# A change to a kernel

A Trainium2 kernel in Tile. Each change is traced through the code before it is run; then its result is given, and at the end why.

## The inputs

From the reference program:

~~~python
D_MODEL = 1024
BATCH = 1
SEQ = 256
DEPTH = 2
MLA_HEADS = 4
MLA_NOPE = 128
MLA_ROPE = 64
MLA_V = 128
MLA_Q_RANK = 384
MLA_KV_RANK = 256
ROPE_THETA = 10000.0
DIFF_HEADS = 4
DIFF_QK = 64
DIFF_V = 2 * DIFF_QK
MIX_WIDTH = MLA_HEADS * MLA_V + DIFF_HEADS * DIFF_V
IN_SIZES = (MLA_Q_RANK, MLA_KV_RANK, MLA_ROPE,
            DIFF_HEADS * 2 * DIFF_QK, DIFF_HEADS * 2 * DIFF_QK, DIFF_HEADS * DIFF_V)
IN_COLS = MLA_Q_RANK + MLA_KV_RANK + MLA_ROPE + 3 * DIFF_HEADS * 2 * DIFF_QK
NUM_BUCKETS = 32
MAX_DISTANCE = 128
D_FF_DENSE = 2816
N_EXPERTS = 8
TOP_K = 2
D_FF_EXPERT = 3584
N_DENSE = (DEPTH + 1) // 2
N_MOE = DEPTH // 2
DN_ALPHA = (2 * DEPTH) ** 0.25
DN_BETA = (8 * DEPTH) ** -0.25
BLOCK_Q = 128
kernel_name = "hybrid_mla_diffattn_deepnorm_moe"
_drawn_inputs = setup_inputs
def setup_inputs(seed: int = 0) -> dict:
    key = jax.random.key(seed)
    ks = jax.random.split(key, 24)
    def nrm(k, shape, scale):
        return jax.random.normal(k, shape, jnp.float32) * scale
    col_scale = jnp.concatenate([jnp.ones((IN_COLS - DIFF_HEADS * DIFF_V,), jnp.float32),
                                 jnp.full((DIFF_HEADS * DIFF_V,), DN_BETA, jnp.float32)])
    return {
        "x": nrm(ks[0], (BATCH, SEQ, D_MODEL), 1.0),
        "rel_bias": nrm(ks[1], (NUM_BUCKETS, DIFF_HEADS), 0.5),
        "w_in": nrm(ks[2], (DEPTH, D_MODEL, IN_COLS), D_MODEL ** -0.5) * col_scale,
        "mla_q_norm": 1.0 + nrm(ks[3], (DEPTH, MLA_Q_RANK), 0.02),
        "mla_kv_norm": 1.0 + nrm(ks[4], (DEPTH, MLA_KV_RANK), 0.02),
        "mla_w_uq": nrm(ks[5], (DEPTH, MLA_Q_RANK, MLA_HEADS * (MLA_NOPE + MLA_ROPE)), MLA_Q_RANK ** -0.5),
        "mla_w_uk": nrm(ks[6], (DEPTH, MLA_KV_RANK, MLA_HEADS * MLA_NOPE), MLA_KV_RANK ** -0.5),
        "mla_w_uv": nrm(ks[7], (DEPTH, MLA_KV_RANK, MLA_HEADS * MLA_V), MLA_KV_RANK ** -0.5 * DN_BETA),
        "diff_lambda": nrm(ks[8], (DEPTH, 4, DIFF_QK), 0.1),
        "diff_norm": 1.0 + nrm(ks[9], (DEPTH, DIFF_V), 0.02),
        "w_o": nrm(ks[10], (DEPTH, MIX_WIDTH, D_MODEL), MIX_WIDTH ** -0.5 * DN_BETA),
        "ln1_g": 1.0 + nrm(ks[11], (DEPTH, D_MODEL), 0.02),
        "ln1_b": nrm(ks[12], (DEPTH, D_MODEL), 0.02),
        "ln2_g": 1.0 + nrm(ks[13], (DEPTH, D_MODEL), 0.02),
        "ln2_b": nrm(ks[14], (DEPTH, D_MODEL), 0.02),
        "ffn_w_gate": nrm(ks[15], (N_DENSE, D_MODEL, D_FF_DENSE), D_MODEL ** -0.5 * DN_BETA),
        "ffn_w_up": nrm(ks[16], (N_DENSE, D_MODEL, D_FF_DENSE), D_MODEL ** -0.5 * DN_BETA),
        "ffn_w_down": nrm(ks[17], (N_DENSE, D_FF_DENSE, D_MODEL), D_FF_DENSE ** -0.5 * DN_BETA),
        "moe_router": nrm(ks[18], (N_MOE, D_MODEL, N_EXPERTS), D_MODEL ** -0.5),
        "moe_w_gate": nrm(ks[19], (N_MOE, N_EXPERTS, D_MODEL, D_FF_EXPERT), D_MODEL ** -0.5 * DN_BETA),
        "moe_w_up": nrm(ks[20], (N_MOE, N_EXPERTS, D_MODEL, D_FF_EXPERT), D_MODEL ** -0.5 * DN_BETA),
        "moe_w_down": nrm(ks[21], (N_MOE, N_EXPERTS, D_FF_EXPERT, D_MODEL), D_FF_EXPERT ** -0.5 * DN_BETA),
    }
def setup_inputs(seed=0):
    import zlib
    import numpy as np
    out = dict(_drawn_inputs(seed))
    spreads = {}
    factors = {'mla_q_norm': 8.0, 'mla_kv_norm': 8.0, 'diff_lambda': 4.604, 'diff_norm': 8.0}
    for name, (base, spread) in spreads.items():
        noise = np.random.default_rng([zlib.crc32(name.encode()), seed]).standard_normal(out[name].shape)
        drawn = base * np.exp(spread * noise) if base else spread * noise
        out[name] = __import__('jax').numpy.asarray(drawn.astype(out[name].dtype))
    for name, factor in factors.items():
        out[name] = (out[name] * factor).astype(out[name].dtype)
    return out
~~~

## The kernel

This version passes the check below. Parts that the changes do not touch are left out, as marked.

~~~python
import math
from contextlib import ExitStack, nullcontext
import numpy as np
import concourse.bass as bass
import concourse.bacc as bacc
import concourse.tile as tile
from concourse import mybir
from concourse.bass_utils import run_bass_kernel_spmd
from concourse.masks import make_identity
F32 = mybir.dt.float32
F32R = mybir.dt.float32r
BF16 = mybir.dt.bfloat16
I32 = mybir.dt.int32
AF = mybir.ActivationFunctionType
ALU = mybir.AluOpType
AX = mybir.AxisListType
PSUM = bass.MemoryType.PSUM
DRAM = bass.MemoryType.DRAM
P = 128
S = 256
D = 1024
KD = D // P
DEPTH = 2
HEADS = 4
NOPE, ROPE = 128, 64
QR, KVR = 384, 256
FF = 2816
E = 8
FE = 3584
RAW, RAW2 = 4, 2
ORDER = [3, 0, 1, 4, 5, 6, 7, 2]
BOUNDS = [32, 64, 96, 128, 160]
NBUCKET = 32
MAXDIST = 128
ALPHA = (2 * DEPTH) ** 0.25
NEG = -1.0e30
C_KV, C_KR, C_DQ, C_DK, C_DV = 384, 640, 704, 1216, 1728
_INS = ['x', 'rel_bias', 'w_in', 'mla_q_norm', 'mla_kv_norm', 'mla_w_uq', 'mla_w_uk', 'mla_w_uv',
# ... lines 39 to 57 left out
def bcast(ap, n=P):
    return bass.AP(tensor=ap.tensor, offset=ap.offset, ap=[[0, n]] + [list(d) for d in ap.ap])
class Route:
    def __init__(self, nc, a, pool, n_experts):
        self.nc, self.pool, self.n = nc, pool, n_experts
        gp, dve = nc.gpsimd, nc.vector
        self.rt = pool.tile([P, KD, E], F32, name="rt")
        self.rt_dram = a['moe_router'][0].rearrange("(k p) e -> p k e", p=P)
        self.iota = pool.tile([P, S], BF16, name="iota")
        gp.iota(self.iota, pattern=[[1, S]], base=0, channel_multiplier=0, allow_small_or_imprecise_dtypes=True)
        self.oh = pool.tile([P, 2, P], F32, name="oh")
    def fetch(self):
        self.nc.gpsimd.dma_start(self.rt, self.rt_dram)
    def logits(self, ps_pool, xT, ident, tmp):
        nc, gp, self.tmp = self.nc, self.nc.gpsimd, tmp
        dve, act, pe = nc.vector, nc.scalar, nc.tensor
        self.tri = tmp.tile([P, 2, P], BF16, name="tri")
# ... lines 75 to 77 left out
        self.low = tmp.tile([P, E, E], F32, name="low")
# ... lines 79 to 81 left out
        rh = tmp.tile([P, KD, E], F32R, name="rth")
        rl = tmp.tile([P, KD, E], F32R, name="rtl")
        act.activation(rh, self.rt, AF.Copy)
        dve.tensor_sub(rl, self.rt, rh.bitcast(F32))
        ps = ps_pool.tile([P, 512], F32, name="tr")
# ... lines 87 to 91 left out
        lt = tmp.tile([E, S], F32, name="lt")
        dve.tensor_copy(lt, ps[:E, :S])
        tp = ps_pool.tile([P, 512], F32, name="tr")
        for t in range(2):
            pe.transpose(tp[:, t * E:(t + 1) * E], lt[:, t * P:(t + 1) * P], ident[:E, :E])
        self.lg = tmp.tile([P, 2, E], F32, name="lg")
        dve.tensor_copy(self.lg.rearrange("p t e -> p (t e)"), tp[:, :2 * E])
    def choose(self):
        pool, dve, lg = self.pool, self.nc.vector, self.lg
        cmp = self.tmp.tile([P, 2, E, E], F32, name="cmp")
        eq = self.tmp.tile([P, 2, E, E], F32, name="eq")
        rank = self.tmp.tile([P, 2, E], F32, name="rank")
        self.maskf = pool.tile([P, 2, E], F32, name="maskf")
        self.maskb = pool.tile([P, 2, E], BF16, name="maskb")
# ... lines 106 to 116 left out
    def places(self, ps_pool):
        nc, pool, tri, maskb, lg = self.nc, self.pool, self.tri, self.maskb, self.lg
        dve, act, pe = nc.vector, nc.scalar, nc.tensor
        ps = ps_pool.tile([P, 512], F32, name="tr")
# ... lines 121 to 125 left out
        self.pos = pool.tile([P, 2, E], F32, name="pos")
        dve.tensor_copy(self.pos.rearrange("p t e -> p (t e)"), ps[:, :2 * E])
        kf = self.tmp.tile([P, E], F32, name="kf")
        self.kind = pool.tile([P, E], I32, name="kind")
# ... lines 130 to 134 left out
        nv = self.tmp.tile([P, 4], F32, name="nv")
        self.gate = gate = pool.tile([P, 2, E], F32, name="gate")
# ... lines 137 to 144 left out
    def kinds(self):
        return [self.nc.values_load(self.kind[0:1, e:e + 1], min_val=0, max_val=len(BOUNDS)) for e in range(self.n)]
def body(ctx, nc, tc, a, out, n_experts=E):
    sync, act, dve, pool, pe = nc.sync, nc.scalar, nc.vector, nc.gpsimd, nc.tensor
    const = ctx.enter_context(tc.tile_pool(name="const", bufs=1))
    raw = ctx.enter_context(tc.tile_pool(name="raw", bufs=RAW))
    dram = ctx.enter_context(tc.tile_pool(name="dram", bufs=1, space=DRAM))
    ident = const.tile([P, P], F32, name="ident")
    make_identity(nc, ident)
    neghalf = const.tile([P, 8], F32, name="neghalf")
    pool.memset(neghalf, -0.5)
    x_sb = const.tile([P, 2, D], F32, name="x_sb")
    def load(ap, src):
        sync.dma_start(ap, src)
        return ap
    def piece(src, parts=1):
        k, n = src.shape[1], src.shape[2]
        t = raw.tile([P, 4096], F32, name="piece")
        v = t[:, :k * n].rearrange("p (a b) -> p a b", b=n)
        for i in range(parts):
            ks = slice(i * k // parts, (i + 1) * k // parts)
            load(v[:, ks], src[:, ks])
        return v
    def rows(ap):
        return ap.rearrange("(k p) f -> p k f", p=P)
    ps_acc = ctx.enter_context(tc.tile_pool(name="ps_acc", bufs=4, space=PSUM))
    ps_mm = ctx.enter_context(tc.tile_pool(name="ps_mm", bufs=2, space=PSUM))
    ps_tr = ctx.enter_context(tc.tile_pool(name="ps_tr", bufs=2, space=PSUM))
    hd = const.tile([P, 2, 512], F32, name="hd")
    route = Route(nc, a, const, n_experts)
    attn = ExitStack()
    units = attn.enter_context(tc.tile_pool(name="units", bufs=1))
    pre = attn.enter_context(tc.tile_pool(name="pre", bufs=1))
    edge = ctx.enter_context(tc.tile_pool(name="edge", bufs=1, side="right"))
    with tc.tile_pool(name="split", bufs=4, side="right") as sp, \
            tc.tile_pool(name="work", bufs=1, side="right") as wk:
        for t in range(2):
            load(x_sb[:, t], a['x'][0, t * P:(t + 1) * P])
        rope = pre.tile([P, 2, 2, 32], F32, name="rope")
        buck = pre.tile([NBUCKET + 1, 2 * S], F32, name="cT0")
        relb = pre.tile([NBUCKET + 1, HEADS], F32, name="relb")
        lamp = pre.tile([P, DEPTH, 4, 64], F32, name="aT1")
        gq = pre.tile([P, DEPTH, 3], F32, name="gq")
        gkv = pre.tile([P, DEPTH, 2], F32, name="gkv")
        gd = pre.tile([P, DEPTH], F32, name="gd")
        bias = pre.tile([P, HEADS, S], F32, name="bias")
        mask = pre.tile([P, S], F32, name="mask")
        neglam = pre.tile([P, DEPTH], F32, name="neglam")
# ... lines 193 to 196 left out
        def small_operands():
            sync.dma_start(relb[:NBUCKET], a['rel_bias'])
            sync.dma_start(buck, a['c_bucket'])
            sync.dma_start(lamp, bcast(a['diff_lambda']))
            sync.dma_start(rope, a['c_rope'].rearrange("(t p) c d -> p t c d", p=P))
            with nc.allow_non_contiguous_dma(reason="a few hundred norm weights"):
                sync.dma_start(gq, a['mla_q_norm'].rearrange("l (k p) -> p l k", p=P))
                sync.dma_start(gkv, a['mla_kv_norm'].rearrange("l (k p) -> p l k", p=P))
                sync.dma_start(gd, a['diff_norm'].rearrange("l p -> p l"))
        def bias_tables():
            tabp = ps_tr.tile([P, 512], F32, name="tr")
            pe.matmul(tabp[:HEADS], relb, buck, start=True, stop=True)
            tab = pre.tile([HEADS, 2 * S], F32, name="cT1")
            dve.tensor_copy(tab, tabp[:HEADS])
            tabd = dram.tile([HEADS, 2 * S], F32, name="tabd")
            pool.dma_start(tabd, tab)
            shifted = pre.tile([P, HEADS, S], F32, name="aT0")
            pool.dma_start(shifted, bass.AP(tensor=tabd.tensor, offset=tabd.offset,
                                            ap=[[1, P], [2 * S, HEADS], [1, S]]))
            return shifted
        def bias_flipped(shifted):
            flip = pre.tile([P, P], F32, name="do")
# ... lines 219 to 221 left out
            for hp in range(2):
                fl = ps_tr.tile([P, 512], F32, name="tr")
# ... lines 224 to 226 left out
            lam = wk.tile([P, DEPTH, 2], F32, name="ss")
            lprod = pre.tile([P, DEPTH * 2, 64], F32, name="ropet")
# ... lines 229 to 238 left out
        def split_into(h, lo, src, after=None):
            hi = act.activation(h, src, AF.Copy)
            with tc.issue_after(after.ins) if after else nullcontext():
                return hi, dve.tensor_sub(lo, src, h.bitcast(F32))
        def split(src, after=None):
            k, n = src.shape[1], src.shape[2]
            h = sp.tile([P, 1024], F32R, name="wh")
            lo = sp.tile([P, 1024], F32R, name="wl")
            hv = h[:, :k * n].rearrange("p (a b) -> p a b", b=n)
            lv = lo[:, :k * n].rearrange("p (a b) -> p a b", b=n)
            split_into(hv, lv, src, after or (norm[-1] if norm else None))
            return hv, lv
        def edge_halves():
            e = edge.tile([P, 2048], F32, name="half")
            return e[:, :D], e[:, D:]
        def early_split(src, parts):
            pair = [p_.rearrange("p (a b) -> p a b", b=src.shape[2]).bitcast(F32R) for p_ in parts]
            split_into(*pair, src)
            return pair
        UNITS = ["qT", "kT", "v", "L0", "L1a", "L1b", "cq", "rk"]
        def unit(name):
            return units.tile([P, 1024], F32, name=name)
        def split_units(srcs):
            out_ = []
            for i, src in enumerate(srcs):
                pair = [unit(UNITS[2 * i + j])[:, :].rearrange("p (a b) -> p a b", b=src.shape[2]).bitcast(F32R)
                        for j in range(2)]
                split_into(*pair, src)
                out_.append(tuple(pair))
            return out_
        def mm3(ps, lt, rt, start, stop):
            pe.matmul(ps, lt[1], rt[0], start=start, stop=False)
            pe.matmul(ps, lt[0], rt[0], start=False, stop=False)
            pe.matmul(ps, lt[0], rt[1], start=False, stop=stop)
        def products(parts):
            for ps, lt, rt, start, stop in parts:
                pe.matmul(ps, lt[0], rt[0], start=start, stop=False)
                pe.matmul(ps, lt[0], rt[1], start=False, stop=False)
            for ps, lt, rt, start, stop in parts:
                pe.matmul(ps, lt[1], rt[0], start=False, stop=stop)
        def at(pair, *idx):
            return tuple(p[idx] for p in pair)
        ALL = slice(None)
        TS = [slice(t * P, (t + 1) * P) for t in range(2)]
        xT = [wk.tile([P, 2, KD, P], F32R, name=n) for n in ("xTh", "xTl")]
        mT = xT
        def to_xT(t, ps_pool=ps_tr, tag="tr"):
            for q in range(2):
                tp = ps_pool.tile([P, 512], F32, name=tag)
                for j in range(4):
                    k = 4 * q + j
                    pe.transpose(tp[:, j * P:(j + 1) * P], x_sb[:, t, k * P:(k + 1) * P], ident)
                last = split_into(*at(xT, ALL, t, slice(4 * q, 4 * q + 4)), tp.rearrange("p (k n) -> p k n", k=4))
            return last
        def power(dst, src, n):
            pool.tensor_tensor(dst, src, neghalf[:, :n], ALU.pow)
        def gain_bias(g, b, l):
            gt, bt = edge_halves()
            pool.dma_start(gt, bcast(a[g][l]))
            pool.dma_start(bt, bcast(a[b][l]))
            return gt, bt
        def layer_norm(t, gb, src):
            st = wk.tile([P, 2, 6], F32, name="st", bufs=2)
# ... lines 302 to 305 left out
            mv = wk.tile([P, 2], F32, name="mv", bufs=2)
            rs = wk.tile([P, 1], F32, name="rs", bufs=2)
# ... lines 308 to 316 left out
        def proj_T(pc, n, evac):
            for m in range(n):
                w = split(pc[:, :, m * P:(m + 1) * P])
                ps = ps_mm.tile([P, 512], F32, name="mm")
                for k in range(KD):
                    mm3(ps[:, :S], at(w, ALL, k), at(xT, ALL, ALL, k), k == 0, k == KD - 1)
                evac(m, ps[:, :S])
        def proj(pc, lT, kt, evac):
            ks, n = pc.shape[1], pc.shape[2]
            pss = [ps_acc.tile([P, 512], F32, name="acc") for _ in range(2)]
            for k0 in range(0, ks, 2):
                kn = min(2, ks - k0)
                w = split(pc[:, k0:k0 + kn])
                for k in range(k0, k0 + kn):
                    for t in range(2):
                        mm3(pss[t][:, :n], at(lT, ALL, t, kt + k), at(w, ALL, k - k0), k == 0, k == ks - 1)
            for t in range(2):
                evac(t, pss[t][:, :n])
        def bank(i):
            return ps_acc.tile([P, 512], F32, name="acc") if i // 2 % 2 else ps_mm.tile([P, 512], F32, name="mm")
        def copy_to(dst):
            return lambda i, ps: act.activation(dst[:, i], ps, AF.Copy)
        def out_proj(pss, lT, w, wk0, k, t, first, last):
            for hf in range(2):
                mm3(pss[t][hf], at(lT, ALL, t, k), at(w, ALL, wk0, slice(hf * 512, (hf + 1) * 512)), first, last)
        def mixer(l, begin):
# ... lines 343 to 348 left out
            pukv = raw.tile([P, 4096], F32, name="piece")
# ... lines 350 to 356 left out
            dv = pre.tile([P, 2, 512], F32, name="dv")
            slabs = [pdv[:, k:k + 2] for k in range(0, KD, 2)]
            ps = [ps_mm.tile([P, 512], F32, name="mm") for _ in range(2)]
            def values(t, k):
                return ps[t], at(xT, ALL, t, k), at(wdv[k // 2], ALL, k % 2), k == 0, k == KD - 1
# ... lines 362 to 378 left out
            cT = [pre.tile([P, 2, 5, P], F32, name=f"cT{j}").bitcast(F32R) for j in range(2)]
            cq = unit("cq")[:, :2 * QR].rearrange("p (t n) -> p t n", t=2)
            ck = pre.tile([P, 2, KVR], F32, name="ck")
            ss = wk.tile([P, 4], F32, name="ss")
# ... lines 383 to 385 left out
            def rotate(dst, src, t, n):
                c = rope[:, t, 0].unsqueeze(1).to_broadcast([P, n, 32])
                s = rope[:, t, 1].unsqueeze(1).to_broadcast([P, n, 32])
                tmp = pre.tile([P, 4, 2, 32], F32, name="ropet")
                sv = src.rearrange("p n (two d) -> p n two d", two=2)
                dv_ = dst.rearrange("p n (two d) -> p n two d", two=2)
                for hf in range(2):
                    dve.tensor_mul(dv_[:, :, hf], sv[:, :, hf], c)
                    dve.tensor_mul(tmp[:, :n, hf], sv[:, :, 1 - hf], s)
                dve.tensor_sub(dv_[:, :, 0], dv_[:, :, 0], tmp[:, :n, 0])
                dve.tensor_add(dv_[:, :, 1], dv_[:, :, 1], tmp[:, :n, 1])
            raw_c = [None] * 4
            def square_sum(i0, dst, n):
                def f(t, ps):
                    raw_c[i0 + t] = ps
                    act.activation(dst[:, t, :n], ps[:, :n], AF.Square, accum_out=ss[:, i0 + t:i0 + t + 1])
                return f
# ... lines 403 to 405 left out
            wuv = early_split(puv, [pre.tile([P, 1024], F32, name=f"aT{j}") for j in range(2)])
# ... lines 407 to 412 left out
            krr = pre.tile([P, 2, 2, 64], F32, name="qr")
            for t in range(2):
                dve.tensor_scalar(cq[:, t], raw_c[t], ss[:, t:t + 1], None, op0=ALU.mult)
                dve.tensor_scalar(ck[:, t, :KVR], raw_c[2 + t][:, :KVR], ss[:, 2 + t:3 + t], None, op0=ALU.mult)
                for j0, n, src, g in ((0, 3, cq, gq), (3, 2, ck, gkv)):
                    tp = ps_tr.tile([P, 512], F32, name="tr")
# ... lines 419 to 427 left out
                tp = ps_tr.tile([P, 512], F32, name="tr")
# ... lines 429 to 433 left out
            def transposed(src, dst, i):
                for kt in range(i + 1):
                    tp = ps_tr.tile([P, 512], F32, name="tr")
                    for h in range(HEADS):
                        pe.transpose(tp[:, h * P:(h + 1) * P], src[:, h, kt * P:(kt + 1) * P], ident)
                    act.activation(dst[kt][:, :, TS[i]], tp.rearrange("p (h n) -> p h n", h=HEADS), AF.Copy)
            def softmax(L):
                nm = wk.tile([P, 4], F32, name="nm", bufs=4)
                sm = wk.tile([P, 4], F32, name="sm", bufs=4)
                dve.tensor_reduce(nm, L, axis=AX.X, op=ALU.max, negate=True)
                for h in range(HEADS):
                    act.activation(L[:, h], L[:, h], AF.Exp, bias=nm[:, h:h + 1], accum_out=sm[:, h:h + 1])
                dve.reciprocal(sm, sm)
                return sm
            def query(h):
                w = split(puq[:, :, h * 192:h * 192 + P])
                ps = bank(h)
                for k in range(3):
                    mm3(ps[:, :S], at(w, ALL, k), at(cT, ALL, ALL, k), k == 0, k == 2)
                act.activation(qnT[:, h], ps[:, :S], AF.Copy)
            diff_L = []
            for i in range(2):
                kn = (i + 1) * P
                off = (1 - i) * P
                if i == 0:
                    L0 = unit("L0").rearrange("p (c h n) -> p c h n", c=2, h=HEADS)
                    L = [L0[:, c] for c in range(2)]
                else:
                    L = [unit(n).rearrange("p (h n) -> p h n", h=HEADS) for n in ("L1a", "L1b")]
# ... lines 463 to 493 left out
            wr = [sp.tile([P, 1024], F32R, name=n)[:, :768].rearrange("p (k h d) -> p k h d", k=3, h=HEADS)
# ... lines 495 to 498 left out
            for t in range(2):
                ps = ps_acc.tile([P, 512], F32, name="acc")
# ... lines 501 to 503 left out
                qr = pre.tile([P, HEADS, 64], F32, name="qr")
                rotate(qr, ps[:, :S].rearrange("p (h d) -> p h d", h=HEADS), t, HEADS)
                tp = ps_tr.tile([P, 512], F32, name="tr")
# ... lines 507 to 510 left out
            for h in range(HEADS):
                hs = slice(h * P, (h + 1) * P)
                ps = bank(h)
                for k in range(2):
                    mm3(ps[:, :S], at(wuk, ALL, k, hs), at(cT, ALL, ALL, 3 + k), k == 0, k == 1)
                act.activation(knT[:, h], ps[:, :S], AF.Copy)
            for t in range(2):
                ps = ps_acc.tile([P, 512], F32, name="acc")
                for k in range(2):
                    mm3(ps, at(cT, ALL, t, 3 + k), at(wuv, ALL, k), k == 0, k == 1)
                act.activation(v[:, t], ps, AF.Copy)
            aT = [pre.tile([P, HEADS, S], F32, name=f"aT{kt}") for kt in range(2)]
            for i in range(2):
                transposed(diff_L[i][0], aT, i)
                ps = ps_acc.tile([P, 512], F32, name="acc")
                for h in range(HEADS):
                    hs = slice(h * P, (h + 1) * P)
                    for kt in range(i + 1):
                        pe.matmul(ps[:, hs], aT[kt][:, h, TS[i]], dv[:, kt, hs], start=kt == 0, stop=kt == i)
                o = pre.tile([P, HEADS, P], F32, name="do")
                pv = ps.rearrange("p (h d) -> p h d", h=HEADS)
                sq = wk.tile([P, 4], F32, name="sq", bufs=2)
# ... lines 533 to 540 left out
                tp = ps_tr.tile([P, 512], F32, name="tr")
# ... lines 542 to 548 left out
            for i in range(2):
                kn = (i + 1) * P
                off = (1 - i) * P
                L = diff_L[i][1]
                pss = [ps_mm.tile([P, 512], F32, name="mm") for _ in range(2)]
                for hp in range(2):
                    os = [pss[hh][:, hp * S:hp * S + kn] for hh in range(2)]
                    for hh in range(2):
                        h = 2 * hp + hh
                        pe.matmul(os[hh], qnT[:, h, TS[i]], knT[:, h, :kn], start=True, stop=False)
                    for hh in range(2):
                        rs = slice(hh * 64, (hh + 1) * 64)
                        pe.matmul(os[hh], qrT[rs, hp, TS[i]], krT[rs, :kn], start=False, stop=True)
                for hh in range(2):
                    dve.scalar_tensor_tensor(
                        L.rearrange("p (hp hh) n -> p hh hp n", hh=2)[:, hh],
                        pss[hh].rearrange("p (h n) -> p h n", h=2)[:, :, :kn],
                        (NOPE + ROPE) ** -0.5, mask[:, off:off + kn].unsqueeze(1).to_broadcast([P, 2, kn]),
                        op0=ALU.mult, op1=ALU.add)
                sm = softmax(L)
                for h in range(HEADS):
                    dve.tensor_scalar(L[:, h], L[:, h], sm[:, h:h + 1], None, op0=ALU.mult)
                mla_L.append(L)
            gb = gain_bias('ln1_g', 'ln1_b', l)
            pss = [[ps_acc.tile([P, 512], F32, name="acc") for _ in range(2)] for _ in range(2)]
            def latent_values(i):
                ps = ps_mm.tile([P, 512], F32, name="mm")
                for h in range(HEADS):
                    hs = slice(h * P, (h + 1) * P)
                    for kt in range(i + 1):
                        pe.matmul(ps[:, hs], v[:, kt, hs], aT[kt][:, h, TS[i]], start=kt == 0, stop=kt == i)
                split_into(*at(mT, ALL, i, slice(0, 4)), ps.rearrange("p (h n) -> p h n", h=HEADS))
            for k in range(4):
                w = split(pwo[1][:, k:k + 1], first_scaled)
                for t in range(2):
                    out_proj(pss, mT, w, 0, 4 + k, t, k == 0, False)
                if k < 2:
                    transposed(mla_L[k], aT, k)
# ... lines 587 to 589 left out
            for t in range(2):
                for k in range(4):
                    out_proj(pss, mT, w[k], 0, k, t, False, k == 3)
            def finish(t):
                norm.append(layer_norm(t, gb, pss[t]))
                to_xT(t)
            return finish
        def dense_ffn(l, begin):
            gb = gain_bias('ln2_g', 'ln2_b', l)
            wg, wu, wd = rows(a['ffn_w_gate'][0]), rows(a['ffn_w_up'][0]), rows(a['ffn_w_down'][0])
            nf = FF // P
            chunks = [(0, 2)] + [(c0, 4) for c0 in range(2, nf, 4)]
            pss = None
            for c0, cn in chunks:
                cs = slice(c0 * P, (c0 + cn) * P)
                pc = [piece(w[:, :, cs]) for w in (wg, wu)]
                pd = piece(wd[:, c0:c0 + cn])
                hT = [pre.tile([P, 2, 4, P], F32, name=f"aT{j}").bitcast(F32R) for j in range(2)]
                if c0 == 0:
                    w = split_units([p_[:, k:k + 4] for p_ in pc for k in (0, 4)])
                    pst = [[p_.tile([P, 512], F32, name=n) for _ in range(2)] for p_, n in ((ps_mm, "mm"), (ps_acc, "acc"))]
                    for t in range(2):
                        begin(t)
                        ps = pst[t]
                        products([(ps[m][:, :S], at(xT, ALL, t, k), at(w[2 * m + k // 4], ALL, k % 4),
                                   k == 0, k == KD - 1) for m in range(2) for k in range(KD)])
                    for t in range(2):
                        ps = pst[t]
                        sg = wk.tile([P, S], F32, name="sg", bufs=2)
                        act.activation(sg, ps[0][:, :S], AF.Silu)
                        dve.tensor_mul(sg, sg, ps[1][:, :S])
                        tp = ps_tr.tile([P, 512], F32, name="tr")
                        for j in range(2):
                            pe.transpose(tp[:, j * P:(j + 1) * P], sg[:, j * P:(j + 1) * P], ident)
                        split_into(*at(hT, ALL, t, slice(0, 2)), tp[:, :S].rearrange("p (j n) -> p j n", j=2))
                    pss = [[ps_acc.tile([P, 512], F32, name="acc") for _ in range(2)] for _ in range(2)]
                else:
                    for j in range(cn):
                        ps = ps_mm.tile([P, 512], F32, name="mm")
                        for m in range(2):
                            w = split(pc[m][:, :, j * P:(j + 1) * P])
                            for k in range(KD):
                                mm3(ps[:, m * S:(m + 1) * S], at(w, ALL, k), at(xT, ALL, ALL, k), k == 0, k == KD - 1)
                        sg = wk.tile([P, S], F32, name="sg", bufs=2)
                        act.activation(sg, ps[:, :S], AF.Silu)
                        dve.tensor_mul(sg, sg, ps[:, S:])
                        split_into(*at(hT, ALL, ALL, j), sg.rearrange("p (t n) -> p t n", t=2))
                if c0 + cn < nf:
                    for j in range(cn):
                        w = split(pd[:, j:j + 1])
                        for t in range(2):
                            out_proj(pss, hT, w, 0, j, t, c0 + j == 0, False)
                else:
                    w = [split(pd[:, j:j + 1]) for j in range(cn)]
                    for t in range(2):
                        for j in range(cn):
                            out_proj(pss, hT, w[j], 0, j, t, False, j == cn - 1)
            def finish(t):
                norm.append(layer_norm(t, gb, pss[t]))
                to_xT(t)
            return finish
# ... lines 651 to 655 left out
        raw2 = ctx.enter_context(tc.tile_pool(name="raw2", bufs=RAW2))
        gate = ExitStack()
        units = gate.enter_context(tc.tile_pool(name="gate", bufs=1))
        tmp = gate.enter_context(tc.tile_pool(name="route", bufs=1))
        w0 = []
        for n in ('moe_w_gate', 'moe_w_up'):
            w0.append(piece(rows(a[n][0, ORDER[0]])[:, :, :512], 2))
        w0[0] = split_units([w0[0][:, k:k + 2] for k in range(0, KD, 2)])
        begin(0)
        w0[1] = [split(w0[1][:, k:k + 2]) for k in range(0, KD, 2)]
        def first_chunk(t, m):
            products([(ps[t][m], at(xT, ALL, t, k), at(w0[m][k // 2], ALL, k % 2), k == 0, k == KD - 1)
                      for k in range(KD)])
        def first_hidden(t):
            act.activation(hd[:, t], ps[t][0], AF.Silu)
            dve.tensor_mul(hd[:, t], hd[:, t], ps[t][1])
        ps = [[p_.tile([P, 512], F32, name=n) for _ in range(2)] for p_, n in ((ps_mm, "mm"), (ps_acc, "acc"))]
# ... lines 673 to 683 left out
        raw3 = ctx.enter_context(tc.tile_pool(name="raw3", bufs=2))
    moe(ctx, nc, tc, a, out, (raw, raw2, raw3, edge), x_sb, hd, route, ident, neghalf, (ps_acc, ps_mm, ps_tr), n_experts)
def moe(ctx, nc, tc, a, out, raws, x_sb, hd, route, ident, neghalf, psums, n_experts):
    sync, act, dve, pool, pe = nc.sync, nc.scalar, nc.vector, nc.gpsimd, nc.tensor
    ps_acc, ps_mm, ps_tr = psums
    sp = ctx.enter_context(tc.tile_pool(name="msplit", bufs=3))
    mc = ctx.enter_context(tc.tile_pool(name="mconst", bufs=1))
    wk = ctx.enter_context(tc.tile_pool(name="mwork", bufs=1))
    def split_into(h, lo, src):
        act.activation(h, src, AF.Copy)
        dve.tensor_sub(lo, src, h.bitcast(F32))
    acc = mc.tile([P, 2, D], F32, name="acc")
    iota, pos, gate = route.iota, route.pos, route.gate
    HS = [slice(0, 512), slice(512, D)]
    def bank(kind):
        p_, n = {"mm": (ps_mm, "mm"), "acc": (ps_acc, "acc"), "tr": (ps_tr, "tr")}[kind]
        return p_.tile([P, 512], F32, name=n)
    def widths(i):
        return [512, 1024, 1024, 1024] if i == 0 else [1024, 1024, 1024, 512]
    flow = []
    for i in range(n_experts):
        ws = widths(i)
        for c in range(len(ws) + 1):
            for m in range(3):
                cc = c if m < 2 else c - 1
                if 0 <= cc < len(ws) and not (i == 0 and cc == 0 and m < 2):
                    flow += [(i, cc, m, h) for h in range(ws[cc] // 256)]
    place = {u: q for q, u in enumerate(flow)}
    raw, raw2, raw3, edge = raws
    pieces = [pool_.tile([P, 4096], F32, name="piece") for pool_ in (raw, raw, raw2, raw2, raw, raw, raw3, raw3)]
    halves = [p_[:, n * 2048:(n + 1) * 2048] for p_ in pieces for n in range(2)] + [edge.tile([P, 2048], F32, name="half")]
    def view(u):
        i, c, m, h = u
        return halves[place[u] % len(halves)].rearrange("p (a b) -> p a b", b=widths(i)[c] if m < 2 else D)
    def fetch(q):
        if q >= len(flow):
            return
        i, c, m, h = u = flow[q]
        w = a[('moe_w_gate', 'moe_w_up', 'moe_w_down')[m]][0, ORDER[i]].rearrange("(k p) n -> p k n", p=P)
        width, off = widths(i)[c], sum(widths(i)[:c])
        v = view(u)
        k = v.shape[1]
        if m < 2:
            sync.dma_start(v, w[:, h * k:(h + 1) * k, off:off + width])
        elif width == 1024:
            w = a['moe_w_down'][0, ORDER[i]].rearrange("(b p j) n -> p b j n", p=P, j=2)
            sync.dma_start(v, w[:, off // 256 + h])
        else:
            k0 = off // P + h * k
            for p in range(2 if q + 1 == len(flow) else 1):
                n = k // 2 if q + 1 == len(flow) else k
                sync.dma_start(v[:, p * n:(p + 1) * n], w[:, k0 + p * n:k0 + (p + 1) * n])
    def done(u):
        fetch(place[u] + len(halves))
    latest = {}
    def picked(src, oh, j0, kind="tr"):
        tp = bank(kind)
        for j in range(4):
            for t in range(2):
                ins = pe.matmul(tp[:, j * P:(j + 1) * P], src[:, t, (j0 + j) * P:(j0 + j + 1) * P], oh[:, t],
                                  start=t == 0, stop=t == 1)
        latest["pick"] = ins
        return tp
    def four(tp):
        return tp.rearrange("p (k n) -> p k n", k=4)
    def onehot(dst, e, off, weight, n=P):
        for t in range(2):
            dve.tensor_scalar(dst[:, t].rearrange("p (g n) -> p g n", n=n),
                              iota[:, off:off + n].unsqueeze(1).to_broadcast([P, P // n, n]),
                              pos[:, t, e:e + 1], weight[:, t, e:e + 1], op0=ALU.is_equal, op1=ALU.mult)
    def shares(sc, e, off, n=P):
        onehot(oh, e, off, gate, n)
        places_of(sc)
    def places_of(sc):
        tp = bank("tr")
        for t in range(2):
            ins = pe.transpose(tp[:, t * P:(t + 1) * P], oh[:, t], ident)
        latest["sc"] = act.activation(sc, tp[:, :S], AF.Copy)
        return ins
    h_all = hd.rearrange("p a b -> p (a b)")
    def whole(tag, n=1024, pool_=wk):
        return pool_.tile([P, n], F32, name=tag)
    def part(tag, pool_=wk):
        return pool_.tile([P, 1024], F32R, name=tag)
    oh = route.oh
    backs = [mc.tile([P, S], F32, name=f"sc{n}") for n in range(2)]
    def scatter(sc, n, total, last=False):
        for t in range(2):
            for hf in range(2):
                pe.matmul(total[t][hf], sc[:n, t * P:(t + 1) * P], hd[:n, hf], start=False, stop=last)
    def bring(sc, e):
        pss = [[bank(k) for _ in range(2)] for k in ("tr", "acc")]
        for t in range(2):
            for hf in range(2):
                pe.matmul(pss[t][hf], sc[:, t * P:(t + 1) * P], hd[:, hf], start=True, stop=True)
        for t in range(2):
            for hf in range(2):
                o = acc[:, t, HS[hf]]
                dve.scalar_tensor_tensor(o, pss[t][hf], gate[:, t, e:e + 1], o, op0=ALU.mult, op1=ALU.add)
    def split(src):
        h, lo = part("wh", sp), part("wl", sp)
        n = src.shape[-1]
        split_into(h[:, :n], lo[:, :n], src)
        return h, lo
    def mm3(ps, lt, rt, start, stop):
        pe.matmul(ps, lt[1], rt[0], start=start, stop=False)
        pe.matmul(ps, lt[0], rt[0], start=False, stop=False)
        return pe.matmul(ps, lt[0], rt[1], start=False, stop=stop)
    class Part:
        def __init__(self, x, hT0, n, off, parts, kinds, sums):
            self.n, self.off, self.parts, self.kinds = n, off, parts, kinds
            self.g = P // n
            self.y = [bank("acc") for _ in range(sums)]
            self.blocks, self.hT0 = 0, hT0
            if parts:
                self.x, self.h, self.hT = None, h_all, [part("hT"), part("hTl")]
                if hT0 is not None:
                    split_into(*[t[:, :512] for t in self.hT], hT0)
            elif not off:
                self.x, self.h, self.hT = x, h_all, [whole("hT")]
            elif off < P:
                self.x, self.h, self.hT = x, whole("h2", 256), [whole("hT2", 256)]
            else:
                if n == P:
                    self.x, self.h, self.hT = whole("wh", pool_=sp), whole("wl", pool_=sp), [whole("wh", pool_=sp)]
                else:
                    self.x, self.h, self.hT = whole("x2", 256), whole("h2", 256), [whole("hT2", 256)]
        def tokens(self, k):
            if self.parts:
                return [t[:, k * P:(k + 1) * P] for t in self.x]
            if self.off == P:
                c0 = k * P if self.n == P else k % 2 * P + k // 2 * self.n
                return self.x[:, c0:c0 + self.n]
            return self.x[:, k * P + self.off:k * P + self.off + self.n]
        def products(self, m, v, k0):
            w = v.shape[2] // self.g
# ... lines 820 to 822 left out
            for k in range(k0, k0 + v.shape[1]):
                at = dict(start=k == 0, stop=k == KD - 1)
                if self.parts and k < 4 and self.x is None:
                    for j, ps in enumerate(self.ps):
                        pe.matmul(ps, xg[:, k * P:(k + 1) * P], v[:, k - k0, j * 512:(j + 1) * 512], **at)
                    continue
                if self.parts:
                    if self.x is None:
                        self.x = [part("xgh"), part("xgl")]
# ... lines 832 to 834 left out
                    for j, ps in enumerate(self.ps):
                        mm3(ps, self.tokens(k), [x[:, j * 512:(j + 1) * 512] for x in s], **at)
                    continue
                for j, ps in enumerate(self.ps):
                    for g in range(self.g):
                        pe.matmul(ps[g * self.n:(g + 1) * self.n, :b], self.tokens(k),
                                  v[:, k - k0, g * w + j * b:g * w + (j + 1) * b], **at)
        def active(self, m, width):
            w = width // self.g
            for j, ps in enumerate(self.ps):
                b = min(w, 512)
                h = self.h[:, j * 512:j * 512 + b]
                if m == 0:
                    act.activation(h, ps[:, :b], AF.Silu)
                else:
                    dve.tensor_mul(h, h, ps[:, :b])
        def into_hT(self, j0, tp):
            n = tp.shape[-1]
            if self.parts:
                split_into(*[x[:, j0:j0 + n] for x in self.hT], tp)
            else:
                act.activation(self.hT[0][:, j0:j0 + n], tp, AF.Copy)
        def turned(self, width):
            self.blocks = width // self.g // P
            for j0 in range(0, self.blocks, 4):
                tp, nb = bank("tr"), min(4, self.blocks - j0)
                for j in range(j0, j0 + nb):
                    b = j // 2 * 256 + j % 2
                    cols = slice(b, b + 255, 2) if width == 1024 else slice(j * P, (j + 1) * P)
                    pe.transpose(tp[:, (j - j0) * P:(j - j0 + 1) * P], self.h[:, cols], ident)
                self.into_hT(j0 * P, tp[:, :nb * P])
        def hidden(self, j):
            if self.blocks:
                c0 = j % self.blocks * P + j // self.blocks * self.n
            elif self.off == P:
                c0 = j * self.n
            elif not self.parts:
                return self.hT0[:, j * P + self.off:j * P + self.off + self.n]
            else:
                c0 = j * P
            x = [t[:, c0:c0 + self.n] for t in self.hT]
            return x if self.parts else x[0]
        def down(self, v, j0, first, last, cut=512):
            w = min(D // self.g, 512)
            for j in range(2):
                at = dict(start=first and j0 + j == 0, stop=last and j == 1)
                if self.parts:
                    s = split(v[:, j])
                    for hf in range(2):
                        latest["down"] = mm3(self.y[hf], self.hidden(j0 + j), [x[:, HS[hf]] for x in s], **at)
                    continue
                for i in range(D // w):
                    y, g, c = self.result(i)
                    for q in range(0, w, cut):
                        b = min(w, cut)
                        latest["down"] = pe.matmul(y[g * self.n:(g + 1) * self.n, c + q:c + q + b], self.hidden(j0 + j),
                                                   v[:, j, i * w + q:i * w + q + b], **at)
        def result(self, i):
            g = i % self.g
            return (self.y[i], 0, 0) if self.n == P else (self.y[g % len(self.y)], g, 0)
        def end(self):
            r0 = self.off % P
            to = hd.rearrange("p a b -> p (a b)")
            w = min(D // self.g, 512)
            for i in range(D // w):
                y, g, c = self.result(i)
                x = act if (i + bool(r0)) % 2 else dve
                copy = act.copy if x is act else dve.tensor_copy
                ins = copy(to[r0:r0 + self.n, i * w:(i + 1) * w], y[g * self.n:(g + 1) * self.n, c:c + w])
                if x is dve:
                    latest["end"] = ins
    A, ACC, TR = "mm", "acc", "tr"
    CLASSES = [[(32, 0, False, (A, A), 2)],
               [(64, 0, False, (A, A), 2)],
               [(64, 0, False, (A, A), 1), (32, 64, False, (ACC, ACC), 1)],
               [(P, 0, True, (A, ACC), 2)],
               [(P, 0, True, (A, A), 2), (32, P, False, (ACC, ACC), 1)],
               [(P, 0, True, (A, A), 2), (P, P, False, (TR, TR), 2)]]
    def pick(q, kind="tr"):
        (act.copy if q else dve.tensor_copy)(xg[:, q * 512:(q + 1) * 512], picked(x_sb, oh, 4 * q, kind))
    def pick_few(src, w, tmp, to):
        n = 32
        tp = bank("tr")
        for t in range(2):
            for g in range(4):
                pe.matmul(tp[g * n:(g + 1) * n, :w], oh[:, t, :n], src[:, t, g * w:(g + 1) * w],
                          start=t == 0, stop=t == 1)
        act.copy(tmp[:, :w], tp[:, :w])
        tp = bank("tr")
        for c in range(0, w, P):
            pe.transpose(tp[:, c:c + P], tmp[:, c:c + P], ident)
        act.copy(to, tp[:, :w])
    def scatter_few(sc, y):
        n = 32
        pss = [bank(k) for k in ("mm", "mm", "tr", "tr")]
        for t in range(2):
            for g, ps in enumerate(pss):
                gs = slice(g * n, (g + 1) * n)
                pe.matmul(ps[:, t * S:(t + 1) * S], sc[gs, t * P:(t + 1) * P], y[gs], start=True, stop=True)
        for g, ps in enumerate(pss):
            o = acc[:, :, g * S:(g + 1) * S]
            dve.tensor_add(o, o, ps.rearrange("p (t n) -> p t n", t=2))
    def bring_weighted(sc, n):
        for t in range(2):
            for hf in range(2):
                ps, o = bank("tr"), acc[:, t, HS[hf]]
                pe.matmul(ps, sc[:n, t * P:(t + 1) * P], hd[:n, hf], start=True, stop=True)
                dve.tensor_add(o, o, ps)
    def expert(i, cls, hT0, mine, sc2):
        e, ws = ORDER[i], widths(i)
        final = i + 1 == n_experts
        parts = [Part(xg, hT0, *p_) for p_ in CLASSES[cls]]
        beyond = [p_ for p_ in parts if p_.off == P]
        few = bool(beyond) and beyond[0].n < P
        def pick_beyond(p_):
            onehot(oh, e, P, route.maskf)
            if few:
                pick_few(x_sb, 256, p_.h, p_.x)
                if i == 0:
                    pick_few(hd, P, p_.h, p_.hT[0][:, :P])
                return
            for src, j0, to in ((x_sb, 0, p_.x[:, :512]), (x_sb, 4, p_.x[:, 512:]), (hd, 0, p_.hT[0][:, :512])):
                if src is x_sb or i == 0:
                    act.activation(to, picked(src, oh, j0), AF.Copy)
        to_pick = beyond[:]
        at_once = cls == 5
        step, turn = len(parts), parts[:]
        def by_turns(units, f):
            for u0 in range(0, len(units), step):
                for p_ in turn:
                    if p_ in to_pick:
                        to_pick.remove(p_)
                        pick_beyond(p_)
                    for u in units[u0:u0 + step]:
                        f(p_, u)
                turn.reverse()
                for u in units[u0:u0 + step]:
                    done(u)
        def down(c):
            n = ws[c] // 256
            cut = 256 if cls == 1 and c == 1 else 512
            by_turns([(i, c, 2, h) for h in range(n)], lambda p_, u: p_.down(
                view(u), 2 * u[3], c == 0, c + 1 == len(ws) and u[3] + 1 == n, cut))
        for c, width in enumerate(ws):
            if i == 0 and c == 0:
                continue
            for m in range(2):
                by_turns([(i, c, m, h) for h in range(width // 256)], lambda p_, u: p_.products(
                    m, view(u), u[3] * (KD * 256 // width)))
                if m == 0 and c > (i == 0) and not at_once:
                    for p_ in parts:
                        p_.turned(ws[c - 1])
                for p_ in turn[::-1]:
                    p_.active(m, width)
            if c:
                down(c - 1)
            if at_once and c + 1 < len(ws):
                for p_ in parts:
                    p_.turned(width)
        for p_ in parts:
            p_.turned(ws[-1])
        if i == 0:
            for t in range(2):
                act.activation(acc[:, t], x_sb[:, t], AF.Copy, scale=ALPHA)
        if beyond:
            shares(sc2, e, P, beyond[0].n)
        if not final:
            onehot(oh, ORDER[i + 1], 0, route.maskf)
        total = None
        if final:
            shares(mine, e, 0)
            total = [[bank(k) for hf in range(2)] for k in ("mm", "tr" if beyond else "acc")]
            for t in range(2):
                for hf in range(2):
                    pe.matmul(total[t][hf], ident, acc[:, t, HS[hf]], start=True, stop=False)
            free = halves[place[i, 2, 2, 0] % len(halves)]
            gb = [free[:, m * D:(m + 1) * D] for m in range(2)]
            for v, n in zip(gb, ('ln2_g', 'ln2_b')):
                sync.dma_start(v, bcast(a[n][1]))
        turn[:] = parts[::-1]
        down(len(ws) - 1)
        for p_ in beyond:
            if few and not final:
                act.copy(p_.h, p_.y[0][:, :S])
                scatter_few(sc2, p_.h)
            else:
                p_.end()
                if final:
                    scatter(sc2, p_.n, total)
                else:
                    bring_weighted(sc2, p_.n)
        used = sum(p_.n for p_ in parts if p_.off < P)
        for r0, r1 in ((32, 64), (64, P), (96, P)):
            if r0 >= used and not (r0 == 96 and used <= 64):
                pool.memset(hd[r0:r1], 0.0)
        for p_ in parts:
            if p_.off < P:
                p_.end()
        if final:
            scatter(mine, P, total, True)
            last_norm(total, gb)
            return
        with tc.issue_after(latest["down"].ins):
            turned = places_of(sc2)
        ahead(i + 1, (pe, turned), (act, latest["sc"]), (dve, latest["end"]))
    def last_norm(z, gb):
        o = out.rearrange("o (t p) d -> p (o t) d", p=P)
        sums = wk.tile([P, 8], F32, name="sums")
        for t in range(2):
            mv = wk.tile([P, 2], F32, name=f"mv{t}")
            rs = wk.tile([P, 1], F32, name=f"rs{t}")
            if t == 0:
                st = wk.tile([P, 2, 6], F32, name="st")
                for hf in range(2):
                    dve.bn_stats(st[:, hf], z[t][hf])
                dve.bn_aggr(mv, st)
                dve.tensor_scalar(mv[:, 1:2], mv[:, 1:2], 1e-5, None, op0=ALU.add)
            else:
                for hf in range(2):
                    act.activation(hd[:, hf], z[t][hf], AF.Copy, scale=-1.0 / (32 * D), accum_out=sums[:, hf:hf + 1])
                act.activation(sums[:, 2:3], sums[:, 0:1], AF.Identity, bias=sums[:, 1:2])
                act.activation(mv[:, 0:1], sums[:, 2:3], AF.Copy, scale=-32.0)
                for hf in range(2):
                    act.activation(hd[:, hf], z[t][hf], AF.Square, scale=1.0 / 32, bias=sums[:, 2:3],
                                   accum_out=sums[:, 4 + hf:5 + hf])
                pool.tensor_tensor(mv[:, 1:2], sums[:, 4:5], sums[:, 5:6], ALU.add)
                pool.tensor_scalar(mv[:, 1:2], mv[:, 1:2], 1e-5, None, op0=ALU.add)
            pool.tensor_tensor(rs, mv[:, 1:2], neghalf[:, :1], ALU.pow)
            for hf in range(2):
                v = acc[:, t, HS[hf]]
                dve.scalar_tensor_tensor(v, z[t][hf], mv[:, 0:1], gb[0][:, HS[hf]], op0=ALU.subtract, op1=ALU.mult)
                dve.scalar_tensor_tensor(v, v, rs, gb[1][:, HS[hf]], op0=ALU.mult, op1=ALU.add)
                sync.dma_start(o[:, t, HS[hf]], v)
    for q in range(len(halves)):
        fetch(q)
    kinds = route.kinds()
    xg = mc.tile([P, 1024], F32, name="xg")
    def ahead(i, *behind):
        for x, ins in behind:
            with tc.issue_after(ins.ins):
                tc.switch_hint({x.engine: kinds[ORDER[i]]}, len(CLASSES), f"expert{i}")
    for i, e in enumerate(ORDER):
        hT0 = None
# ... lines 1078 to 1084 left out
        else:
            for q in range(2):
                pick(q, "mm")
            bring(backs[(i - 1) % 2], ORDER[i - 1])
        for cls in tc.Switch(kinds[e], len(CLASSES), f"expert{i}"):
            expert(i, cls, hT0, backs[i % 2], backs[(i + 1) % 2])
def kernel(**inputs):
    nc = bacc.Bacc("TRN2", target_bir_lowering=False, num_devices=1)
    arrays, aps = {}, {}
    given = {name: np.ascontiguousarray(inputs[name]) for name in _INS}
    for name, v in {**given, **constants()}.items():
        arrays[f"in_{name}_dram"] = v
        aps[name] = nc.dram_tensor(f"in_{name}_dram", v.shape, mybir.dt.from_np(v.dtype), kind="ExternalInput").ap()
    out = nc.dram_tensor("out_0_dram", (1, S, D), F32, kind="ExternalOutput").ap()
    with tile.TileContext(nc) as tc, ExitStack() as ctx:
        body(ctx, nc, tc, aps, out)
    r = run_bass_kernel_spmd(nc, [arrays], core_ids=[0])
    return r.results[0]["out_0_dram"]
~~~

## The check

Each version is built for the chip and then run in the instruction-level simulator with its race detector on. The run must end, and the outputs must be finite and agree with the reference within bounds. A version can fail by a data race, a semaphore race, a deadlock, NaN or inf, wrong values, a read of memory that it has not written, or a refusal by the build. The simulator fills memory that was never written with NaN and refuses most reads of bytes that still belong to an earlier tile. Tile gives a tile its slot at its first write; tiles of one tag take their slots in the order in which the code first writes them, while other ready work may be reordered; a deadlock over slots is found when the kernel is built. The race detector takes semaphore waits and drains, with what follows from them, as order. Queue order serves between TensorE's matmuls and transposes, except in the row-tile case below; on another engine it does not order a compute instruction's write after an earlier compute instruction's read, whatever the distance. It also counts as data races, when nothing orders them, two engines on one PSUM bank and 32-partition quadrant, reads included; two matmuls from different row tiles of one tiling mode into one bank and quadrant; and two Pool instructions in which different Q7 cores both read or both write the same 16 partitions, the cores being counted from each operand's start partition. A wait on an engine's compute instruction covers its earlier compute instructions. Most reads of SBUF or PSUM bytes last written under another tensor's name are refused, padding included.

## Change 1, to the kernel above

~~~diff
--- before.py
+++ after.py
@@ -880,8 +880,9 @@
                 at = dict(start=first and j0 + j == 0, stop=last and j == 1)
                 if self.parts:
                     s = split(v[:, j])
-                    for hf in range(2):
-                        latest["down"] = mm3(self.y[hf], self.hidden(j0 + j), [x[:, HS[hf]] for x in s], **at)
+                    for q in range(0, D, cut):
+                        latest["down"] = mm3(self.y[q // 512][:, q % 512:q % 512 + cut], self.hidden(j0 + j),
+                                             [x[:, q:q + cut] for x in s], **at)
                     continue
                 for i in range(D // w):
                     y, g, c = self.result(i)
@@ -944,6 +945,9 @@
         e, ws = ORDER[i], widths(i)
         final = i + 1 == n_experts
         parts = [Part(xg, hT0, *p_) for p_ in CLASSES[cls]]
+        grouped = final and parts[0].n == 32
+        if grouped:
+            parts[0].y = parts[0].y[:1]
         beyond = [p_ for p_ in parts if p_.off == P]
         few = bool(beyond) and beyond[0].n < P
         def pick_beyond(p_):
@@ -972,9 +976,9 @@
                     done(u)
         def down(c):
             n = ws[c] // 256
-            cut = 256 if cls == 1 and c == 1 else 512
+            cut = 256 if c == 1 and cls in ((1, 3, 5) if i else (1, 4)) else 512
             by_turns([(i, c, 2, h) for h in range(n)], lambda p_, u: p_.down(
-                view(u), 2 * u[3], c == 0, c + 1 == len(ws) and u[3] + 1 == n, cut))
+                view(u), 2 * u[3], c == 0, c + 1 == len(ws) and u[3] + 1 == n, 512 if p_.off else cut))
         for c, width in enumerate(ws):
             if i == 0 and c == 0:
                 continue
@@ -1002,7 +1006,7 @@
             onehot(oh, ORDER[i + 1], 0, route.maskf)
         total = None
         if final:
-            shares(mine, e, 0)
+            shares(mine, e, 0, 32 if grouped else P)
             total = [[bank(k) for hf in range(2)] for k in ("mm", "tr" if beyond else "acc")]
             for t in range(2):
                 for hf in range(2):
@@ -1023,6 +1027,19 @@
                     scatter(sc2, p_.n, total)
                 else:
                     bring_weighted(sc2, p_.n)
+        if grouped:
+            y = whole("h2", 256)
+            dve.tensor_copy(y[:, :P], parts[0].y[0][:, :P])
+            act.copy(y[:, P:], parts[0].y[0][:, P:S])
+            for r in range(2):
+                for t in range(2):
+                    for hf in range(2):
+                        g = 2 * hf + (r + t) % 2
+                        gs = slice(g * 32, (g + 1) * 32)
+                        pe.matmul(total[t][hf][:, g % 2 * S:(g % 2 + 1) * S], mine[gs, t * P:(t + 1) * P], y[gs],
+                                  start=False, stop=r == 1)
+            last_norm(total, gb)
+            return
         used = sum(p_.n for p_ in parts if p_.off < P)
         for r0, r1 in ((32, 64), (64, P), (96, P)):
             if r0 >= used and not (r0 == 96 and used <= 64):
~~~

### Trace

1. The diff, hunk by hunk.
- Hunk 1 (`Part.down`, `parts` branch): the two 512-wide `mm3` calls become `D // cut` calls into column slices of `self.y[q // 512]` (PSUM tag "acc").
- Hunk 2: `grouped` is set for the final expert with `n == 32` (class 0). It trims `parts[0].y` to one "acc" bank.
- Hunk 3: `cut` is 256 at `c == 1` for more classes. Parts with `off` get 512.
- Hunk 4: `shares(mine, e, 0, 32)` when grouped. It touches `oh`, `mine` and a "tr" bank.
- Hunk 5: a new grouped tail. An SBUF tile "h2" is filled by a VectorE copy and a ScalarE copy out of `y[0]`. Eight matmuls go into `total`, then `last_norm` and a return.

2. Hunks 1 and 3: does a second `start=True` land in a bank with an open group? `at = dict(start=first and j0 + j == 0, ...)` and `first` is `c == 0`. `cut` is 256 only when `c == 1`. At `c == 0`, `q` is 0 and 512, which reproduces the old `y[0]` and `y[1]` full-bank writes and sets the written-bits on all 512 columns. At `c == 1`, `q` is 0, 256, 512, 768, giving `y[0][:, 0:256]`, `y[0][:, 256:512]`, `y[1][:, 0:256]`, `y[1][:, 256:512]`, with moving slices `x[:, q:q + 256]`. All have `start=False`, so they accumulate where the bits are set. `stop` needs `c + 1 == len(ws) == 4`, so it is never raised at `c == 1`. The columns match.

3. `512 if p_.off else cut`: class 1 has `off` 0 and keeps its 256. Class 2 had 512 and keeps it. The `(32, P)` and `(P, P, False)` parts had 512 and keep it. `latest["down"]` still holds the last matmul that `mm3` returns. Nothing changes for these parts.

4. Hunk 2: the layout of the result. For `n = 32`: `g = 4` and `w = min(1024 // 4, 512) = 256`. `result(i)` returns `self.y[g % 1]`, which is `y[0]`, for `i = 0..3`. The output is `y[0][g*32:(g+1)*32, 0:256]`, holding D columns `g*256:(g+1)*256`. Each group has its own quadrant. The Trainium skill, "PSUM — Partial Sum Buffer", states that groups in different quadrants of one bank are independent, so the four `start=True` writes do not clear each other. The lhsT `hidden(j)` spans all 128 partitions, so these are column tiles and not row tiles.

5. Slots of "acc" (`bufs=4`). Before: `y[0]`, `y[1]` and two `total[1]` banks, four in all. After: `y[0]`, plus `total[1][0..1]`, since `beyond` is empty in class 0. The dropped `y[1]` is never written in this branch, so it takes no slot. Three of four slots are live, and no slot cycle arises.

6. Hunk 4: `onehot(oh, e, 0, gate, 32)` views `oh[:, t]` as 4 groups of 32 and broadcasts `iota[:, 0:32]`, so column `g*32 + s` holds the gate of the token at place `s`. `places_of` transposes this, and `mine[g*32 + s, t*128 + p]` repeats the same 32 rows in each quadrant. All 128 × 256 elements of `mine` are written by `act.activation(sc, tp[:, :S], ...)` before any read.

7. Hunk 5, the copies. `y = whole("h2", 256)` comes from `wk`. In class 0, `off` is 0 and `self.h` is `h_all`, so no other "h2" tile is live in this branch. VectorE writes `y[:, :128]` and ScalarE writes `y[:, 128:256]`, together all of `y`. Both read bank `y[0]` on all four quadrants. This is the same PSUM tile, and Tile serializes two engines on one bank within a tensor, so that pair is ordered. The read columns 0:256 on all 128 partitions were written in step 4.

8. The eight matmuls by hand, with `g = 2*hf + (r + t) % 2`:
- r=0, t=0: hf=0 gives g=0 into `total[0][0][:, 0:256]`; hf=1 gives g=2 into `total[0][1][:, 0:256]`.
- r=0, t=1: g=1 into `total[1][0][:, 256:512]`; g=3 into `total[1][1][:, 256:512]`.
- r=1, t=0: g=1 into `total[0][0][:, 256:512]`; g=3 into `total[0][1][:, 256:512]`.
- r=1, t=1: g=0 into `total[1][0][:, 0:256]`; g=2 into `total[1][1][:, 0:256]`.

Values: bank `hf`, half `g % 2` is D columns `hf*512 + (g % 2)*256`, which equals `g*256` and matches step 4. Each bank was seeded over all 512 columns by `pe.matmul(total[t][hf], ident, acc[...], start=True)`, so `start=False` adds. The arithmetic is right.

9. Operand legality. `mine[gs, ...]` and `y[gs]` start at the same partition, 0, 32, 64 or 96. K is 32, M is 128 and N is 256, within one bank. Matching start partitions give a valid row tile, as "TensorE: Matmul & The Clock Gate" of the Trainium skill requires.

10. Do two row tiles write the same bank and quadrant? The row tile follows the start partition of the operands. From step 8:
- `total[0][0]` takes row tile 0 (matmul 1) and row tile 32 (matmul 5).
- `total[0][1]` takes 64 and 96.
- `total[1][0]` takes 32 and 0.
- `total[1][1]` takes 96 and 64.

Every output spans 128 partitions, so all four quadrants are shared. All eight matmuls have the same 32 × 128 tiling mode. The PSUM page says that different row tiles cannot access one bank at the same time and that software must synchronise them. It also says disjoint columns do not avoid the collision.

11. What orders matmul 1 and matmul 5? Two TensorE instructions get queue order only from Tile, and the check does not accept queue order across row tiles. Between them stand only matmuls 2 to 4, into other banks, with no drain. All eight read the same `mine` and `y`, written before the loop.
- The reads `y[gs]` cover columns 0:256, so matmul 1 already waits for both copies.
- Matmul 5 needs no new wait that could follow from the completion of matmul 1.
- The loop order, with `r` outermost, only spaces the pair four instructions apart.

By contrast, `scatter_few` gives each `g` its own bank through `pss = [bank(k) for k in (...)]`, so one bank sees one row tile there. The new tail drops that separation, and the four pairs are unordered.

12. Is the branch run? It needs the final expert, `ORDER[7] = 2`, in class 0, presumably at most `BOUNDS[0] = 32` tokens. `choose` and `places` are partly left out, so the count cannot be formed. The even share is 256·2/8 = 64. `BOUNDS` reaches past 160, which allows for skewed routing. A tail written for this one class suggests the drawn inputs reach it, but the printed lines do not prove this.

13. Removed on the grouped path: the `pool.memset(hd...)`, `p_.end()` and `scatter`. `last_norm` only writes `hd[:, hf]` as scratch, and it reads `total` and `gb`, both written earlier. No read loses its writer.

14. Weighing. The cut changes, the slot count, the layout and the values close in steps 2 to 9. The one open fault is in steps 10 and 11: matmuls from different row tiles into one `total` bank with only queue order between them. It occurs on every schedule when class 0 runs for the last expert. If that class is not taken, the version should pass. The forecast is a data race, a PSUM bank conflict in the grouped tail.

Verdict before the run: it fails with a data race (chance of passing: 27 in 100).

### Result

The version failed with a data race.

~~~text
PsumBankConflict: PSUM bank conflict (core 0): PE WRITE(mm_41933) and the earlier PE WRITE(mm_41933) both use PSUM bank 4, partitions 0-31, and nothing orders them: the earlier instruction is PE instruction #6705 and engine PE is only synchronized with PE instructions through #6704. PSUM collision: two Tensor Engine matmuls from different row tiles (stationary operands at SBUF partitions 0 and 32, tiling mode 32x128) write the same PSUM bank quadrant (partitions 0-127 and 0-127) without ordering. The PE array runs different row tiles of one tiling mode concurrently; on trn2 this is NRT error 1004 (PSUM_COLLISION) at 4 or more fp32 columns per matmul and silently wrong sums at 1-2 columns.
Prior Instruction I-41962 :  PE Matmult wait:S[Activation_49]>=1368 out=[dt.float32@mm_41933_set:[[512, 128], [1, 256]]] in=[dt.float32@h2_41959_set:[[256, 32], [1, 256]], dt.float32@sc1_4567_set:[[256, 32], [1, 128]]] start_tensor_calc=False stop_tensor_calc=False tile_size=(32, 128) tile_position=(0, 0)  update:S[PE_49]++1
Current Instruction I-41966 :  PE Matmult out=[dt.float32@mm_41933_set+256:[[512, 128], [1, 256]]] in=[dt.float32@h2_41959_set+8192:[[256, 32], [1, 256]], dt.float32@sc1_4567_set+8192:[[256, 32], [1, 128]]] start_tensor_calc=False stop_tensor_calc=True tile_size=(32, 128) tile_position=(32, 0)  update:S[PE_49]++1
~~~

## Trying a fix

Steps 10 and 11 found this fault: `total[0][0]`, printed as `mm_41933` in bank 4, is written by PE #6705 from row tile 0 and four matmuls later from row tile 32. A repair must give each bank one row tile, so each second group moves beside its neighbour during evacuation.

~~~diff
--- before.py
+++ after.py
@@ -1029,14 +1029,13 @@
                     bring_weighted(sc2, p_.n)
         if grouped:
-            y = whole("h2", 256)
-            dve.tensor_copy(y[:, :P], parts[0].y[0][:, :P])
-            act.copy(y[:, P:], parts[0].y[0][:, P:S])
-            for r in range(2):
-                for t in range(2):
-                    for hf in range(2):
-                        g = 2 * hf + (r + t) % 2
-                        gs = slice(g * 32, (g + 1) * 32)
-                        pe.matmul(total[t][hf][:, g % 2 * S:(g % 2 + 1) * S], mine[gs, t * P:(t + 1) * P], y[gs],
-                                  start=False, stop=r == 1)
+            bands = [slice(hf * 64, hf * 64 + 32) for hf in range(2)]
+            for g in range(4):
+                copy = act.copy if g % 2 else dve.tensor_copy
+                copy(hd[bands[g // 2], g // 2, g % 2 * S:(g % 2 + 1) * S],
+                     parts[0].y[0][g * 32:(g + 1) * 32, :S])
+            for t in range(2):
+                for hf in range(2):
+                    pe.matmul(total[t][hf], mine[bands[hf], t * P:(t + 1) * P], hd[bands[hf], hf],
+                              start=False, stop=True)
             last_norm(total, gb)
             return
~~~

Every `total[t][hf]` now receives one narrow matmul, from row tile 0 or 64 by `hf`, so no two row tiles meet in a bank. The repeated rows of `mine` match both bands, and each band of `hd` holds all 512 columns. New risks are the partition-shifting copies, of a kind `end` already makes, the shared `y[0]` bank, which Tile serializes, and the reuse of `hd`. A fault later in the final tail could still be hidden. Chance of passing: 88 in 100.

The patched version passed the check.

The run confirms that with one row tile per `total` bank the check passes; the patched version was not run on a chip. This cures the fault. It is not the only repair, though the text before the run says that one must give each bank one row tile: a semaphore wait that orders the two matmuls would also do. Given up are the eight 256-column matmuls over four row tiles, now four of 512 columns over two, and the two 128-partition copies, now four of 32 partitions. The `cut` changes and the one-bank `y` stay, but no run tested them alone.

## Why change 1 failed

The rule stands in the message and in the Trainium skill, "PSUM — Partial Sum Buffer": different row tiles may not access one bank at the same time, and software must synchronise them. Before the change, `scatter(mine, P, total, True)` used all 128 partitions, so no two row tiles met in a `total` bank.

By that page such overlap raises error 1004 at four or more fp32 columns; these write 256 (chip not run).

The trace in hindsight. Steps 10 and 11 decided it, and they hold. One remark in step 12 is false: the list `BOUNDS` ends at 160 and does not reach past it, though the forecast does not rest on this. Step 12 rested on left-out lines (`choose`, `places`) and on a guess that the last expert falls in class 0; the message settles that the grouped tail ran. The `cut` changes of steps 2 and 3 stand in the patched version, so the check objects to them on none of the classes it ran. The two copies of step 7 were replaced, but both engines still read `y[0]` there. The other three bank pairs of step 10 are not in the message; the patch removes them too.

To carry over. When new matmuls take operands from different 32-partition slices (`mine[gs]`, `y[gs]`), list for each PSUM bank which row tiles write it. Two row tiles of one tiling mode in one bank and quadrant need separate PSUM tiles or quadrants, operands moved onto one row tile, or a semaphore wait or drain between them; disjoint columns and a few instructions of spacing do not order them.
